# A change to a kernel

A Trainium2 kernel in Tile. Each change is traced through the code before it is run; then its result is given, and at the end why.

## The inputs

From the reference program:

~~~python
D_MODEL = 2048
BATCH = 1
SEQ = 256
DEPTH = 2
D_MIX = D_MODEL
HEAD_DIM = 128
D_ATTN = D_MIX // 2
D_GMLP = D_MIX - D_ATTN
N_HEADS = D_ATTN // HEAD_DIM
GMLP_GROUP = 128
N_GMLP_GROUPS = D_GMLP // GMLP_GROUP
CHUNK = 128
DILATED_PATTERNS = ((128, 1), (512, 4), (2048, 16))
BLK = 64
ROPE_THETA = 10000.0
D_FF = -(-(8 * D_MODEL) // (3 * 256)) * 256
D_IN = 3 * D_ATTN + 2 * D_GMLP
EPS = 1e-6
NEG = -1e30
kernel_name = "hybrid_dilated_attn_gmlp_encoder"
_drawn_inputs = setup_inputs
def setup_inputs(seed: int = 0) -> dict:
    key = jax.random.key(seed)
    ks = jax.random.split(key, 14)
    f32 = jnp.float32
    nrm = lambda k, shape, scale: jax.random.normal(k, shape, f32) * scale
    gain = lambda k, shape: 1.0 + 0.02 * jax.random.normal(k, shape, f32)
    return {
        "x": jax.random.normal(ks[0], (BATCH, SEQ, D_MODEL), f32),
        "norm1_g": gain(ks[1], (DEPTH, D_MODEL)),
        "w_in": nrm(ks[2], (DEPTH, D_MODEL, D_IN), D_MODEL ** -0.5),
        "gmlp_ln_g": gain(ks[3], (DEPTH, D_GMLP)),
        "w_spatial": nrm(ks[4], (DEPTH, N_GMLP_GROUPS, CHUNK, CHUNK), CHUNK ** -0.5),
        "b_spatial": gain(ks[5], (DEPTH, N_GMLP_GROUPS, CHUNK)),
        "mix_norm_attn_g": gain(ks[6], (DEPTH, D_ATTN)),
        "mix_norm_gmlp_g": gain(ks[7], (DEPTH, D_GMLP)),
        "w_out": nrm(ks[8], (DEPTH, D_MIX, D_MODEL), D_MIX ** -0.5),
        "norm2_g": gain(ks[9], (DEPTH, D_MODEL)),
        "w_gate": nrm(ks[10], (DEPTH, D_MODEL, D_FF), D_MODEL ** -0.5),
        "w_up": nrm(ks[11], (DEPTH, D_MODEL, D_FF), D_MODEL ** -0.5),
        "w_down": nrm(ks[12], (DEPTH, D_FF, D_MODEL), D_FF ** -0.5),
        "final_g": gain(ks[13], (D_MODEL,)),
    }
def setup_inputs(seed=0):
    import zlib
    import numpy as np
    out = dict(_drawn_inputs(seed))
    spreads = {}
    factors = {'gmlp_ln_g': 5.87,
     'b_spatial': 5.575,
     'mix_norm_attn_g': 3.695,
     'mix_norm_gmlp_g': 3.834,
     'norm2_g': 3.74,
     'final_g': 2.786}
    for name, (base, spread) in spreads.items():
        noise = np.random.default_rng([zlib.crc32(name.encode()), seed]).standard_normal(out[name].shape)
        drawn = base * np.exp(spread * noise) if base else spread * noise
        out[name] = __import__('jax').numpy.asarray(drawn.astype(out[name].dtype))
    for name, factor in factors.items():
        out[name] = (out[name] * factor).astype(out[name].dtype)
    return out
~~~

## The kernel

This version passes the check below.

~~~python
from contextlib import ExitStack
import concourse.bass as bass
import concourse.tile as tile
from concourse import mybir
from concourse._compat import with_exitstack
from concourse.masks import make_identity
F32 = mybir.dt.float32
F32R = mybir.dt.float32r
AF = mybir.ActivationFunctionType
ALU = mybir.AluOpType
AX = mybir.AxisListType
P = 128
D = 2048
SEQ = 256
DEPTH = 2
NT = SEQ // P
HD = 128
NH = 8
DA = NH * HD
DG = D - DA
NG = DG // P
DFF = 5632
DIN = 3 * DA + 2 * DG
NB = 512
KD = D // P
EPS = 1e-6
NEG = -1e30
SCALE = HD ** -0.5
KR = 4
GC = 2 * KD + 2 * 8
FF_PARTS = (4, 4, 3)
CH = 1024
KCH = {"tok": 2, "feat": 4}
LA_DMA = 3
LA_SPLIT = 3
START = 2
WARM = 4
PACE = 2
PACED = ("q", "k")
TAIL = 3
TERMS = ((0, 0), (0, 1), (1, 0))
W_IN = tuple(
    [("v", "tok", 2 * DA + i * NB, i) for i in range(2)]
    + [(what, "feat", c + m * 2 * P, m) for m in range(NH // 2) for what, c in (("q", 0), ("k", DA))]
    + [("gv", "tok", 3 * DA + DG + i * NB, i) for i in range(2)]
    + [("u", "tok", 3 * DA + i * NB, i) for i in range(2)]
)
def _units():
    for l in range(DEPTH):
        for what, form, col, idx in W_IN:
            yield l, "w_in", form, 0, KD, col, what, idx
        for what, row, kt in (("oa", 0, NH), ("og", DA, NG)):
            for m in range(KD // 2):
                yield l, "w_out", "feat", row, kt, m * 2 * P, what, m
        j0 = 0
        for i, nj in enumerate(FF_PARTS):
            for m in range(2 * j0, 2 * (j0 + nj)):
                yield l, "w_gate", "feat", 0, KD, m * 2 * P, "gate", m
                yield l, "w_up", "feat", 0, KD, m * 2 * P, "up", m
            form, width = ("feat", 2 * P) if l + 1 < DEPTH else ("tok", NB)
            for m in range(D // width):
                yield l, "w_down", form, j0 * NB, nj * KR, m * width, f"down{i}", m
            j0 += nj
@with_exitstack
def encoder_kernel(ctx: ExitStack, tc: tile.TileContext, x, w, ws, lng, cols, fg, cs, msk, out):
    nc = tc.nc
    PSUM = bass.MemoryType.PSUM
    cpool = ctx.enter_context(tc.tile_pool(name="const", bufs=1))
    xpool = ctx.enter_context(tc.tile_pool(name="x", bufs=5))
    hpool = ctx.enter_context(tc.tile_pool(name="h", bufs=4))
    mpool = ctx.enter_context(tc.tile_pool(name="mf", bufs=5))
    rawp = ctx.enter_context(tc.tile_pool(name="raw", bufs=4))
    hip = ctx.enter_context(tc.tile_pool(name="hi", bufs=4))
    lop = ctx.enter_context(tc.tile_pool(name="lo", bufs=4))
    s4p = ctx.enter_context(tc.tile_pool(name="s4", bufs=4))
    s2p = ctx.enter_context(tc.tile_pool(name="s2", bufs=2))
    smp = ctx.enter_context(tc.tile_pool(name="small", bufs=4))
    mmp = ctx.enter_context(tc.tile_pool(name="mm", bufs=2, space=PSUM))
    sdp = ctx.enter_context(tc.tile_pool(name="sd", bufs=4, space=PSUM))
    ctx.enter_context(tc.manual_schedule())
    ident = cpool.tile([P, P], F32, name="ident")
    make_identity(nc, ident)
    ones = cpool.tile([P, P], F32, name="ones")
    nc.vector.memset(ones, 1.0)
    mhalf = cpool.tile([P, 1], F32, name="mhalf")
    nc.vector.memset(mhalf, -0.5)
    early = cpool.tile([P, 1], F32, name="early")
    nc.scalar.activation(out=early, in_=ones[:, :1], func=AF.Copy)
    warm = sdp.tile([P, P], F32, tag="sd", name="warm")
    for _ in range(WARM):
        nc.tensor.matmul(warm, lhsT=ident, rhs=ident, start=True, stop=True)
    xt = [xpool.tile([P, KR, SEQ], F32, tag="x", name=f"xt_{b}") for b in range(KD // KR)]
    colt = cpool.tile([P, DEPTH * (GC + NG)], F32, name="colt")
    cst = cpool.tile([P, 2, SEQ], F32, name="cst")
    mskt = cpool.tile([P, NT, SEQ], F32, name="mskt")
    csr = cpool.tile([P, 2, SEQ], F32, name="csr")
    def load_x(k0, k1):
        b = k0 // KR
        nc.sync.dma_start(out=xt[b][:, k0 - b * KR:k1 - b * KR, :], in_=x[:, k0:k1, :])
    def xpair(m):
        return xt[m // 2][:, 2 * (m % 2):2 * (m % 2) + 2, :]
    def gcol(l, which, k):
        return colt[:, l * GC + {"n1": 0, "a": KD, "g": KD + 8, "n2": KD + 16}[which] + k:][:, 0:1]
    def bcol(l, g):
        c = DEPTH * GC + l * NG + g
        return colt[:, c:c + 1]
    tasks = []
    state = {"slot": 0, "seq": 0, "pace": 0}
    def spawn(gen, delay=0, cost=1, rank=1):
        state["seq"] += 1
        tasks.append([state["slot"] + delay, (rank, state["seq"]), gen, cost])
    def step(task):
        try:
            n = next(task[2])
            task[0] = state["slot"] + (n or 0)
        except StopIteration:
            tasks.remove(task)
    busy = lambda: units[chunks[state["slot"]][0]][6] in PACED
    def run_side(limit=2):
        done = 0
        for task in sorted(tasks, key=lambda z: z[1]):
            if done >= limit:
                break
            if task[0] <= state["slot"]:
                if task[3] > 1:
                    if state["slot"] < state["pace"]:
                        continue
                    state["pace"] = state["slot"] + (PACE if busy() else 1)
                step(task)
                done += task[3]
    def force(cond):
        while not cond():
            assert tasks, "nothing left to run"
            step(min(tasks, key=lambda z: (z[0], z[1])))
    class KTiles:
        def __init__(self, pool, tag, name):
            self.t = pool.tile([P, KR, 2, SEQ], F32R, tag=tag, name=name)
            self.ready = [False] * KR
        def part(self, hl, k, t):
            return self.t[:, k, hl, t * P:(t + 1) * P]
    def put_split(kt, k, src, g):
        hi = kt.t[:, k, 0, :]
        nc.scalar.activation(out=hi, in_=src, func=AF.Copy, scale=g)
        nc.vector.scalar_tensor_tensor(
            out=kt.t[:, k, 1, :], in0=src, scalar=g, in1=hi.bitcast(F32), op0=ALU.mult, op1=ALU.subtract
        )
        kt.ready[k] = True
    def put_split2(kt, k, src):
        hi = kt.t[:, k:k + 2, 0, :]
        nc.scalar.activation(out=hi, in_=src, func=AF.Copy)
        nc.vector.tensor_tensor(out=kt.t[:, k:k + 2, 1, :], in0=src, in1=hi.bitcast(F32), op=ALU.subtract)
        kt.ready[k] = kt.ready[k + 1] = True
    def split_evac(dst, src):
        hi, lo = (dst[:, i].rearrange("p a b -> p (a b)") for i in range(2))
        nc.scalar.activation(out=hi, in_=src, func=AF.Copy)
        nc.vector.tensor_tensor(out=lo, in0=src, in1=hi.bitcast(F32), op=ALU.subtract)
    def transposes(src, k, name):
        ps = sdp.tile([P, 2, NT, P], F32, tag="sd", name=name)
        for j in range(2):
            for t in range(NT):
                nc.tensor.transpose(ps[:, j, t, :], src[:, t, (k + j) * P:(k + j + 1) * P], ident)
        return ps
    def rstd_of(ss, n, name):
        r = smp.tile([P, NT], F32, tag="rstd", name=f"rstd_{name}", bufs=4)
        nc.vector.tensor_scalar(out=r, in0=ss, scalar1=1.0 / n, scalar2=EPS, op0=ALU.mult, op1=ALU.add)
        nc.gpsimd.tensor_tensor(out=r, in0=r, in1=mhalf.to_broadcast([P, NT]), op=ALU.pow)
        return r
    def rstd_over_features(sq, n, name):
        ps = sdp.tile([P, NT], F32, tag="sd", name=f"ss_{name}")
        for t in range(NT):
            nc.tensor.matmul(
                ps[:, t:t + 1], lhsT=sq[:, t * P:(t + 1) * P], rhs=ones[:, :1], start=True, stop=True
            )
        return rstd_of(ps, n, name)
    def to_row(r, name):
        diag = s2p.tile([P, NT, P], F32, tag="sm", name=f"diag_{name}")
        for t in range(NT):
            nc.vector.tensor_scalar(out=diag[:, t, :], in0=ident, scalar1=r[:, t:t + 1], scalar2=None, op0=ALU.mult)
        yield 1
        ps = sdp.tile([P, SEQ], F32, tag="sd", name=f"row_{name}")
        nc.tensor.matmul(ps, lhsT=ones, rhs=diag.rearrange("p t q -> p (t q)"), start=True, stop=True)
        row = smp.tile([P, SEQ], F32, tag="rb", name=f"rb_{name}", bufs=1)
        nc.scalar.activation(out=row, in_=ps, func=AF.Copy)
        return row
    class Norm:
        def __init__(self, l, which):
            self.l, self.which = l, which
            self.acc = s2p.tile([P, 2, SEQ], F32, tag="acc", name=f"acc_{which}_{l}", bufs=1)
            self.blocks = [None] * (KD // KR)
            self.n = 0
            self.rstd = self.rb = None
        def put(self, m):
            l, w = self.l, self.which
            b, k = divmod(2 * m, KR)
            if self.blocks[b] is None:
                self.blocks[b] = KTiles(hpool, "h", f"h_{w}_{l}_{b}")
            for j in range(2):
                put_split(self.blocks[b], k + j, xt[b][:, k + j, :], gcol(l, w, 2 * m + j))
        def square(self, m):
            assert m == self.n
            if m == 0:
                nc.scalar.activation(out=self.acc, in_=xpair(m), func=AF.Square)
            else:
                sq = s2p.tile([P, 2, SEQ], F32, tag="junk", name=f"sq_{self.which}_{self.l}_{m}", bufs=1)
                nc.scalar.activation(out=sq, in_=xpair(m), func=AF.Square)
                nc.gpsimd.tensor_tensor(out=self.acc, in0=self.acc, in1=sq, op=ALU.add)
            self.n += 1
        def finish(self):
            name = f"{self.which}_{self.l}"
            a0 = self.acc[:, 0, :]
            nc.vector.tensor_tensor(out=a0, in0=a0, in1=self.acc[:, 1, :], op=ALU.add)
            yield 1
            self.rstd = rstd_over_features(a0, D, name)
            yield 1
            self.rb = yield from to_row(self.rstd, name)
        def pair(self, m):
            self.square(m)
            yield 1
            self.put(m)
            if self.n == KD // 2:
                yield from self.finish()
        def early(self, m, wait):
            self.put(m)
            yield wait
            self.square(m)
            if self.n == KD // 2:
                yield 1
                yield from self.finish()
        def scale(self, t):
            force(lambda: self.rstd is not None)
            return self.rstd[:, t:t + 1]
        def row(self):
            force(lambda: self.rb is not None)
            return self.rb
        def lhs(self, k):
            force(lambda: self.blocks[k // KR] is not None and self.blocks[k // KR].ready[k % KR])
            return self.blocks[k // KR], k % KR
    class Mixer:
        def __init__(self, l, norm):
            self.l, self.norm = l, norm
            self.qk = {}
            self.done_heads = 0
            self.a = [None, None]
            self.g = [None, None]
            self.s2 = s2p.tile([P, SEQ], F32, tag="s2a", name=f"s2a_{l}", bufs=1)
            self.o = None
            self.ssg = smp.tile([P, NT, 2], F32, tag="ssg", name=f"ssg_{l}")
            self.v = [None, None]
            self.u = [None, None]
            self.gv = None
            self.csr = False
            self.gv_ready = False
        def load(self):
            l = self.l
            self.lng = s4p.tile([P, DG], F32, tag="s4", name=f"lng_{l}")
            self.ws = s4p.tile([P, NG, P], F32, tag="s4", name=f"ws_{l}")
            nc.sync.dma_start(out=self.ws, in_=ws[l])
            nc.sync.dma_start(out=self.lng, in_=lng[l:l + 1, :].to_broadcast([P, DG]))
            yield 0
        def rope(self, name, m, ps):
            s = s2p.tile([P, 2, SEQ], F32, tag="rp", name=f"s_{name}_{self.l}_{m}", bufs=3)
            nc.scalar.activation(out=s, in_=ps[:, :, SEQ:], func=AF.Copy)
            nc.vector.tensor_tensor(out=s, in0=ps[:, :, :SEQ], in1=s, op=ALU.add)
            spawn(self.turn(name, m, s), rank=0)
        def turn(self, name, m, s):
            while self.norm.rb is None:
                yield 1
            if not self.csr:
                nc.vector.tensor_tensor(
                    out=csr, in0=cst, in1=self.norm.rb.rearrange("p (a t) -> p a t", a=1).to_broadcast([P, 2, SEQ]), op=ALU.mult
                )
                self.csr = True
            a = s2p.tile([P, 2, SEQ], F32, tag="rp", name=f"ra_{name}_{self.l}_{m}", bufs=3)
            b = s2p.tile([P, 2, SEQ], F32, tag="rp", name=f"rb_{name}_{self.l}_{m}", bufs=3)
            cos, sin = csr[:, 0:1, :], csr[:, 1:2, :]
            nc.gpsimd.tensor_tensor(out=a, in0=s, in1=cos.to_broadcast([P, 2, SEQ]), op=ALU.mult)
            h = HD // 2
            for to, of in ((slice(0, h), slice(h, HD)), (slice(h, HD), slice(0, h))):
                nc.vector.tensor_tensor(out=b[to], in0=s[of], in1=sin[of].to_broadcast([h, 2, SEQ]), op=ALU.mult)
            yield 1
            nc.gpsimd.tensor_tensor(out=a, in0=a, in1=b, op=ALU.add)
            yield 1
            dst = s4p.tile([P, 2, 2, SEQ], F32R, tag="s4", name=f"{name}T_{self.l}_{m}")
            split_evac(dst, a.rearrange("p f t -> p (f t)"))
            self.qk[name, m] = dst
            if name == "k":
                for f in range(2):
                    spawn(self.head(2 * m + f), delay=2, cost=2)
        def value(self, half, ps):
            while self.norm.rstd is None:
                yield 1
            v = mpool.tile([P, 2, NT, NB], F32R, tag="mf", name=f"v_{self.l}_{half}")
            if half == 0:
                self.o = mpool.tile([P, NH, SEQ], F32, tag="mf", name=f"o_{self.l}")
            for t in range(NT):
                nc.scalar.activation(out=v[:, 0, t, :], in_=ps[:, t], func=AF.Copy, scale=self.norm.scale(t))
                nc.vector.scalar_tensor_tensor(
                    out=v[:, 1, t, :], in0=ps[:, t], scalar=self.norm.scale(t), in1=v[:, 0, t, :].bitcast(F32),
                    op0=ALU.mult, op1=ALU.subtract,
                )
                yield 1
            self.v[half] = v
        def head(self, h):
            l = self.l
            m, f = divmod(h, 2)
            half, hh = divmod(h, 4)
            q, k = self.qk["q", m], self.qk["k", m]
            sp = sdp.tile([P, NT, SEQ], F32, tag="sd", name=f"sp_{l}_{h}")
            for t in range(NT):
                for n, (a, b) in enumerate(TERMS):
                    nc.tensor.matmul(
                        sp[:, t, :], lhsT=q[:, a, f, t * P:(t + 1) * P], rhs=k[:, b, f, :],
                        start=(n == 0), stop=(n == len(TERMS) - 1),
                    )
            sm = s2p.tile([P, NT, SEQ], F32, tag="sm", name=f"sm_{l}_{h}")
            nc.vector.scalar_tensor_tensor(
                out=sm.rearrange("p t k -> p (t k)"), in0=sp.rearrange("p t k -> p (t k)"), scalar=SCALE,
                in1=mskt.rearrange("p t k -> p (t k)"), op0=ALU.mult, op1=ALU.add,
            )
            mx = smp.tile([P, NT], F32, tag="mx", name=f"mx_{l}_{h}")
            nc.vector.tensor_reduce(out=mx, in_=sm, axis=AX.X, op=ALU.max, negate=True)
            den = smp.tile([P, NT], F32, tag="den", name=f"den_{l}_{h}")
            for t in range(NT):
                nc.scalar.activation(
                    out=sm[:, t, :], in_=sm[:, t, :], func=AF.Exp, bias=mx[:, t:t + 1], accum_out=den[:, t:t + 1]
                )
            rden = smp.tile([P, NT], F32, tag="rden", name=f"rden_{l}_{h}")
            nc.vector.reciprocal(out=rden, in_=den)
            for t in range(NT):
                nc.vector.tensor_scalar(
                    out=sm[:, t, :], in0=sm[:, t, :], scalar1=rden[:, t:t + 1], scalar2=None, op0=ALU.mult
                )
            yield 3
            pt = sdp.tile([P, NT, NT, P], F32, tag="sd", name=f"ptp_{l}_{h}")
            for c in range(NT):
                for t in range(NT):
                    nc.tensor.transpose(pt[:, c, t, :], sm[:, t, c * P:(c + 1) * P], ident)
            pT = s2p.tile([P, 2, NT, SEQ], F32R, tag="pT", name=f"pT_{l}_{h}")
            split_evac(pT, pt.rearrange("p c t q -> p (c t q)"))
            yield 2
            while self.v[half] is None:
                yield 1
            v = self.v[half]
            op = sdp.tile([P, SEQ], F32, tag="sd", name=f"op_{l}_{h}")
            for c in range(NT):
                for n, (a, b) in enumerate(TERMS):
                    nc.tensor.matmul(
                        op, lhsT=v[:, a, c, hh * HD:(hh + 1) * HD], rhs=pT[:, b, c, :],
                        start=(c == 0 and n == 0), stop=(c == NT - 1 and n == len(TERMS) - 1),
                    )
            nc.scalar.activation(out=self.o[:, h, :], in_=op, func=AF.Copy, scale=gcol(l, "a", h))
            if self.done_heads == 0:
                nc.scalar.activation(out=self.s2, in_=op, func=AF.Square)
            else:
                sq = s2p.tile([P, SEQ], F32, tag="junk", name=f"sqa_{l}_{h}", bufs=1)
                nc.scalar.activation(out=sq, in_=op, func=AF.Square)
                nc.vector.tensor_tensor(out=self.s2, in0=self.s2, in1=sq, op=ALU.add)
            self.done_heads += 1
            if self.done_heads == NH:
                yield 2
                r = rstd_over_features(self.s2, DA, f"a_{l}")
                yield 1
                r = yield from to_row(r, f"a_{l}")
                for b in range(2):
                    self.a[b] = KTiles(mpool, "mf", f"a_{l}_{b}")
                    for k in range(0, KR, 2):
                        yield 1
                        src = self.o[:, b * KR + k:b * KR + k + 2, :]
                        nc.vector.tensor_tensor(
                            out=src, in0=src, in1=r.rearrange("p (a t) -> p a t", a=1).to_broadcast([P, 2, SEQ]), op=ALU.mult
                        )
                        put_split2(self.a[b], k, src)
        def gate_v(self, half, ps):
            if self.gv is None:
                self.gv = mpool.tile([P, NT, DG], F32, tag="mf", name=f"gv_{self.l}")
                self.bn = smp.tile([P, NT, 2, 6], F32, tag="bn", name=f"bn_{self.l}", bufs=1)
            for t in range(NT):
                dst = self.gv[:, t, half * NB:(half + 1) * NB]
                nc.scalar.activation(out=dst, in_=ps[:, t], func=AF.Gelu, scale=self.norm.scale(t))
                nc.vector.bn_stats(out=self.bn[:, t, half, :], in_=dst)
            if half == 1:
                spawn(self.layernorm())
        def layernorm(self):
            l = self.l
            mv = smp.tile([P, NT, 2], F32, tag="mv", name=f"mv_{l}", bufs=1)
            for t in range(NT):
                nc.vector.bn_aggr(out=mv[:, t, :], in_=self.bn[:, t])
            ve = smp.tile([P, NT], F32, tag="ve", name=f"ve_{l}", bufs=1)
            nc.vector.tensor_scalar(out=ve, in0=mv[:, :, 1], scalar1=EPS, scalar2=None, op0=ALU.add)
            r = smp.tile([P, NT], F32, tag="lnr", name=f"lnr_{l}", bufs=1)
            nc.gpsimd.tensor_tensor(out=r, in0=ve, in1=mhalf.to_broadcast([P, NT]), op=ALU.pow)
            yield 1
            for t in range(NT):
                nc.vector.tensor_scalar(
                    out=self.gv[:, t, :], in0=self.gv[:, t, :], scalar1=mv[:, t, 0:1], scalar2=r[:, t:t + 1],
                    op0=ALU.subtract, op1=ALU.mult,
                )
                nc.vector.tensor_tensor(out=self.gv[:, t, :], in0=self.gv[:, t, :], in1=self.lng, op=ALU.mult)
                yield 1
            yield 1
            self.gv_ready = True
        def gate_u(self, half, ps):
            u = s4p.tile([P, NT, NB], F32, tag="s4", name=f"u_{self.l}_{half}")
            for t in range(NT):
                nc.scalar.activation(out=u[:, t, :], in_=ps[:, t], func=AF.Gelu, scale=self.norm.scale(t))
            spawn(self.gating(half, u))
        def gating(self, half, u):
            l = self.l
            while not self.gv_ready:
                yield 1
            for g0 in (0, 2):
                mp = sdp.tile([P, 2, NT, P], F32, tag="sd", name=f"mix_{l}_{half}_{g0}")
                for j in range(2):
                    g = half * 4 + g0 + j
                    nc.tensor.matmul(
                        mp[:, j], lhsT=self.ws[:, g, :], rhs=self.gv[:, :, g * P:(g + 1) * P], start=True, stop=True
                    )
                for j in range(2):
                    g = half * 4 + g0 + j
                    uu = u[:, :, (g0 + j) * P:(g0 + j + 1) * P]
                    nc.vector.scalar_tensor_tensor(
                        out=uu, in0=mp[:, j], scalar=bcol(l, g), in1=uu, op0=ALU.add, op1=ALU.mult
                    )
                yield 1
            for t in range(NT):
                junk = s2p.tile([P, NB], F32, tag="junk", name=f"junkg_{l}_{half}_{t}", bufs=1)
                nc.scalar.activation(out=junk, in_=u[:, t, :], func=AF.Square, accum_out=self.ssg[:, t, half:half + 1])
            self.u[half] = u
            if half == 0:
                return
            tot = smp.tile([P, NT], F32, tag="totg", name=f"totg_{l}")
            nc.vector.tensor_tensor(out=tot, in0=self.ssg[:, :, 0], in1=self.ssg[:, :, 1], op=ALU.add)
            r = rstd_of(tot, DG, f"g_{l}")
            yield 1
            for b, u in enumerate(self.u):
                for t in range(NT):
                    nc.scalar.activation(out=u[:, t, :], in_=u[:, t, :], func=AF.Copy, scale=r[:, t:t + 1])
                yield 2
                kt = KTiles(mpool, "mf", f"g_{l}_{b}")
                self.g[b] = kt
                for k in (0, 2):
                    ps = transposes(u, k, f"tpg_{l}_{b}_{k}")
                    yield 1
                    for j in range(2):
                        put_split(kt, k + j, ps[:, j].rearrange("p t q -> p (t q)"), gcol(l, "g", b * KR + k + j))
        def lhs_a(self, k):
            force(lambda: self.a[k // KR] is not None and self.a[k // KR].ready[k % KR])
            return self.a[k // KR], k % KR
        def lhs_g(self, k):
            force(lambda: self.g[k // KR] is not None and self.g[k // KR].ready[k % KR])
            return self.g[k // KR], k % KR
    def add_halves(m, ps):
        xb = xpair(m)
        for i in range(2):
            nc.vector.tensor_tensor(out=xb, in0=ps[:, :, i * SEQ:(i + 1) * SEQ], in1=xb, op=ALU.add)
    class Ffn:
        def __init__(self, l, norm):
            self.l, self.norm = l, norm
            self.blocks = {}
            self.nat = None
        def scaled(self, what, m, ps):
            t = s4p.tile([P, 2, 2, SEQ], F32, tag="s4", name=f"{what}_{self.l}_{m}")
            rb = self.norm.row().rearrange("p (a t) -> p a t", a=1).to_broadcast([P, 4, SEQ])
            nc.vector.tensor_tensor(
                out=t.rearrange("p f a t -> p (f a) t"), in0=ps.rearrange("p f (a t) -> p (f a) t", a=2), in1=rb,
                op=ALU.mult,
            )
            return t
        def gate(self, m, ps):
            t = self.scaled("gt", m, ps)
            sil = s2p.tile([P, 2, SEQ], F32, tag="sm", name=f"sil_{self.l}_{m}")
            nc.vector.tensor_tensor(out=sil, in0=t[:, :, 0, :], in1=t[:, :, 1, :], op=ALU.add)
            nc.scalar.activation(out=sil, in_=sil, func=AF.Silu)
            self.sil = sil
        def up(self, m, ps):
            t = self.scaled("up", m, ps)
            ff = t[:, :, 0, :]
            nc.vector.tensor_tensor(out=ff, in0=ff, in1=t[:, :, 1, :], op=ALU.add)
            nc.vector.tensor_tensor(out=ff, in0=ff, in1=self.sil, op=ALU.mult)
            j, k = divmod(2 * m, KR)
            if j not in self.blocks:
                self.blocks[j] = KTiles(mpool, "mf", f"ff_{self.l}_{j}")
            put_split2(self.blocks[j], k, ff)
        def lhs(self, k):
            j = k // KR
            force(lambda: j in self.blocks and self.blocks[j].ready[k % KR])
            return self.blocks[j], k % KR
        def turn(self):
            self.nat = []
            for b in range(D // NB):
                nat = xpool.tile([P, NT, NB], F32, tag="x", name=f"xn_{b}")
                for t in range(NT):
                    ps = sdp.tile([P, KR, P], F32, tag="sd", name=f"tpx_{b}_{t}")
                    for k in range(KR):
                        nc.tensor.transpose(ps[:, k, :], xt[b][:, k, t * P:(t + 1) * P], ident)
                    yield 1
                    nc.scalar.activation(out=nat[:, t, :], in_=ps.rearrange("p k d -> p (k d)"), func=AF.Copy)
                self.nat.append(nat)
                yield 1
        def down(self, n, ps, ts=range(NT)):
            force(lambda: self.nat is not None and len(self.nat) > n)
            for t in ts:
                xb = self.nat[n][:, t, :]
                nc.vector.tensor_tensor(out=xb, in0=ps[:, t], in1=xb, op=ALU.add)
    class Final:
        def __init__(self, nat):
            self.nat = nat
            self.ss = smp.tile([P, NT, D // NB], F32, tag="ssx", name="ss_f", bufs=1)
            self.fg = hpool.tile([P, D], F32, tag="h", name="fg")
            nc.sync.dma_start(out=self.fg, in_=fg.to_broadcast([P, D]))
            self.pre = smp.tile([P, NT], F32, tag="pre", name="pre_f", bufs=1)
        def square(self, b, t):
            junk = s2p.tile([P, NB], F32, tag="junk", name=f"junk_f_{b}_{t}", bufs=1)
            nc.scalar.activation(
                out=junk, in_=self.nat[b][:, t, :], func=AF.Square, accum_out=self.ss[:, t, b:b + 1]
            )
        def block(self, b):
            for t in range(NT):
                self.square(b, t)
            for t in range(NT):
                xb = self.nat[b][:, t, :]
                nc.vector.tensor_tensor(out=xb, in0=xb, in1=self.fg[:, b * NB:(b + 1) * NB], op=ALU.mult)
            if b == D // NB - 2:
                tot = smp.tile([P, NT], F32, tag="tot", name="tot_f", bufs=1)
                nc.vector.tensor_reduce(out=tot, in_=self.ss[:, :, :b + 1], axis=AX.X, op=ALU.add)
                nc.vector.tensor_scalar(
                    out=self.pre, in0=tot, scalar1=1.0 / D, scalar2=EPS, op0=ALU.mult, op1=ALU.add
                )
            yield 0
        def last(self, t):
            n = D // NB - 1
            self.square(n, t)
            ms = smp.tile([P, 1], F32, tag="msf", name=f"ms_f_{t}", bufs=2)
            nc.vector.tensor_scalar(
                out=ms, in0=self.ss[:, t, n:n + 1], scalar1=1.0 / D, scalar2=self.pre[:, t:t + 1],
                op0=ALU.mult, op1=ALU.add,
            )
            r = smp.tile([P, 1], F32, tag="rf", name=f"r_f_{t}", bufs=2)
            nc.gpsimd.tensor_tensor(out=r, in0=ms, in1=mhalf, op=ALU.pow)
            for b in range(n + 1):
                sl = slice(b * NB, (b + 1) * NB)
                xb = self.nat[b][:, t, :]
                if b == n:
                    nc.vector.scalar_tensor_tensor(
                        out=xb, in0=xb, scalar=r, in1=self.fg[:, sl], op0=ALU.mult, op1=ALU.mult
                    )
                elif b == 1:
                    nc.scalar.activation(out=xb, in_=xb, func=AF.Copy, scale=r)
                else:
                    nc.vector.tensor_scalar(out=xb, in0=xb, scalar1=r, scalar2=None, op0=ALU.mult)
                nc.sync.dma_start(out=out[t * P:(t + 1) * P, sl], in_=xb)
    norms, mixers, ffns = {}, {}, {}
    final = None
    last_part = f"down{len(FF_PARTS) - 1}"
    def before(l, what, idx):
        nonlocal final
        if (what, idx) == ("v", 0):
            mixers[l] = Mixer(l, norms["n1", l])
        elif (what, idx) == ("gv", 1):
            spawn(mixers[l].load())
        elif (what, idx) == ("og", 0):
            norms["n2", l] = Norm(l, "n2")
        elif (what, idx) == ("gate", 0):
            ffns[l] = Ffn(l, norms["n2", l])
            if l + 1 == DEPTH:
                spawn(ffns[l].turn(), delay=8)
        elif (what, idx) == (last_part, 0):
            if l + 1 < DEPTH:
                norms["n1", l + 1] = Norm(l + 1, "n1")
            else:
                final = Final(ffns[l].nat)
    def lhs(l, what, idx, k):
        if what == "oa":
            return mixers[l].lhs_a(k)
        if what == "og":
            return mixers[l].lhs_g(k)
        if what in ("gate", "up"):
            return norms["n2", l].lhs(k)
        if what.startswith("down"):
            return ffns[l].lhs(sum(FF_PARTS[:int(what[4:])]) * KR + k)
        return norms["n1", l].lhs(k)
    def done(l, what, idx, ps, ts=range(NT)):
        if what in ("q", "k"):
            mixers[l].rope(what, idx, ps)
        elif what == "v":
            spawn(mixers[l].value(idx, ps), rank=0)
        elif what == "gv":
            mixers[l].gate_v(idx, ps)
        elif what == "u":
            mixers[l].gate_u(idx, ps)
        elif what in ("oa", "og"):
            add_halves(idx, ps)
            if what == "og":
                spawn(norms["n2", l].pair(idx), delay=1)
        elif what == "gate":
            ffns[l].gate(idx, ps)
        elif what == "up":
            ffns[l].up(idx, ps)
        elif l + 1 < DEPTH:
            add_halves(idx, ps)
            if what == last_part:
                spawn(norms["n1", l + 1].pair(idx), delay=1)
        else:
            ffns[l].down(idx, ps, ts)
            if what == last_part:
                if idx < D // NB - 1:
                    spawn(final.block(idx), delay=2)
                else:
                    for t in ts:
                        final.last(t)
    units = list(_units())
    chunks = [(u, k) for u, un in enumerate(units) for k in range(0, un[4], KCH[un[2]])]
    raw_t, hl_t = {}, {}
    pos = {"dma": 0, "split": 0}
    def dma_to(i):
        while pos["dma"] <= min(i, len(chunks) // 2 - 1):
            r = pos["dma"]
            t = rawp.tile([P, 2, CH], F32, tag="raw", name=f"raw_{r}")
            if r < START:
                for c in range(2):
                    nc.sync.dma_start(out=t[:, c], in_=w[r, :, c])
                    if r == 0 and c == 0:
                        load_x(2, KR)
            else:
                nc.sync.dma_start(out=t, in_=w[r])
            raw_t[r] = t
            pos["dma"] += 1
    def split_to(i):
        while pos["split"] <= min(i, len(chunks) - 1):
            c = pos["split"]
            src = raw_t[c // 2][:, c % 2]
            hi = hip.tile([P, CH], F32R, tag="hi", name=f"hi_{c}")
            lo = lop.tile([P, CH], F32R, tag="lo", name=f"lo_{c}")
            pieces = 2 if c == 0 else 1
            for p in range(pieces):
                sl = slice(p * CH // pieces, (p + 1) * CH // pieces)
                nc.scalar.activation(out=hi[:, sl], in_=src[:, sl], func=AF.Copy)
                nc.vector.tensor_tensor(out=lo[:, sl], in0=src[:, sl], in1=hi[:, sl].bitcast(F32), op=ALU.subtract)
            kc = KCH[units[chunks[c][0]][2]]
            hl_t[c] = tuple(z.rearrange("p (k n) -> p k n", k=kc) for z in (hi, lo))
            if c % 2:
                del raw_t[c // 2]
            pos["split"] += 1
    norms["n1", 0] = Norm(0, "n1")
    load_x(0, 2)
    nc.sync.dma_start(out=colt, in_=cols)
    for b in range(KD // KR):
        dma_to(b)
        if b + 1 < KD // KR:
            load_x((b + 1) * KR, (b + 2) * KR)
    nc.sync.dma_start(out=cst, in_=cs)
    nc.sync.dma_start(out=mskt, in_=msk)
    first = [norms["n1", 0].early(m, 5) for m in range(KD // 2)]
    next(first[0])
    split_to(0)
    next(first[1])
    for m, gen in enumerate(first):
        spawn(gen, delay=m + 3 if m < 2 else m - 2)
    ps, ready = None, []
    for i, (u, k0) in enumerate(chunks):
        state["slot"] = i
        l, _, form, _, kt, _, what, idx = units[u]
        dma_to(i // 2 + LA_DMA)
        split_to(i + min(LA_SPLIT, 1 + i // 2))
        if k0 == 0:
            before(l, what, idx)
            ps = mmp.tile([P, 2, NB], F32, tag="mm", name=f"mm_{u}")
            bank = [ps, mmp.tile([P, 2, NB], F32, tag="mm", name="mm_end") if u + 1 == len(units) else ps]
        acts = [lhs(l, what, idx, k0 + j) for j in range(KCH[form])]
        ready.append((k0, acts, hl_t.pop(i)))
        if i + 1 < len(chunks) and i >= len(chunks) - TAIL:
            continue
        for t in range(2):
            for k1, acts, wt in ready:
                for j, (a, ka) in enumerate(acts):
                    k = k1 + j
                    if form == "tok":
                        for n, (hl, wl) in enumerate(TERMS):
                            nc.tensor.matmul(
                                bank[t][:, t], lhsT=a.part(hl, ka, t), rhs=wt[wl][:, j, :],
                                start=(k == 0 and n == 0), stop=(k == kt - 1 and n == len(TERMS) - 1),
                            )
                        continue
                    lo_first = k == kt - 1
                    for wl in (1, 0) if lo_first else (0, 1):
                        nc.tensor.matmul(
                            ps[:, t, :SEQ if wl else 2 * SEQ], lhsT=wt[wl][:, j, t * P:(t + 1) * P],
                            rhs=a.t[:, ka, 0, :] if wl else a.t[:, ka].rearrange("p a t -> p (a t)"),
                            start=(k == 0 and wl == 0), stop=(lo_first and wl == 0),
                        )
            if i + 1 == len(chunks):
                done(l, what, idx, bank[t], (t,))
        ready.clear()
        if k0 + KCH[form] == kt and i + 1 < len(chunks):
            done(l, what, idx, ps)
        run_side()
    force(lambda: not tasks)
_NAMES = ["x", "w", "ws", "lng", "cols", "fg", "cs", "msk"]
def _stream(np, weights):
    parts = []
    for l, name, form, row, kt, col, _, _ in _units():
        kc = KCH[form]
        n = CH // kc
        a = weights[name][l, row:row + kt * P, col:col + n].reshape(kt // kc, kc, P, n)
        parts.append(a.transpose(0, 2, 1, 3).reshape(kt // kc, P, CH))
    a = np.concatenate(parts)
    return a.reshape(len(a) // 2, 2, P, CH).transpose(0, 2, 1, 3)
def _constants(np):
    pos = np.arange(SEQ, dtype=np.float32)
    inv = np.float32(10000.0) ** (-np.arange(0, HD, 2, dtype=np.float32) / np.float32(HD))
    ang = (pos[:, None] * inv[None, :].astype(np.float32)).astype(np.float32)
    cos, sin = np.cos(ang), np.sin(ang)
    cs = np.stack([np.concatenate([cos, cos], 1).T, np.concatenate([sin, -sin], 1).T], 1).astype(np.float32)
    i = np.arange(SEQ)
    d = i[None, :] - i[:, None]
    count = np.zeros((SEQ, SEQ), np.int64)
    for window, dil in ((128, 1), (512, 4), (2048, 16)):
        side = window // (2 * dil)
        count += (d % dil == 0) & (np.abs(d) // dil <= side)
    m = np.where(count > 0, np.log(np.maximum(count, 1)), NEG).astype(np.float32)
    m = m.reshape(NT, P, SEQ).transpose(1, 0, 2)
    return np.ascontiguousarray(cs), np.ascontiguousarray(m)
def kernel(x, norm1_g, w_in, gmlp_ln_g, w_spatial, b_spatial, mix_norm_attn_g, mix_norm_gmlp_g, w_out,
           norm2_g, w_gate, w_up, w_down, final_g):
    import numpy as np
    import concourse.bacc as bacc
    from concourse.bass_utils import run_bass_kernel_spmd
    f = lambda a: np.asarray(a)
    x, w_spatial, final_g = f(x), f(w_spatial), f(final_g)
    per = [np.concatenate([f(g)[l].reshape(-1, P).T for g in (norm1_g, mix_norm_attn_g, mix_norm_gmlp_g, norm2_g)], 1)
           for l in range(DEPTH)]
    per += [f(b_spatial)[l].T for l in range(DEPTH)]
    cs, msk = _constants(np)
    data = {
        "x": x.reshape(SEQ, KD, P).transpose(2, 1, 0),
        "w": _stream(np, {"w_in": f(w_in), "w_out": f(w_out), "w_gate": f(w_gate), "w_up": f(w_up), "w_down": f(w_down)}),
        "ws": w_spatial.transpose(0, 3, 1, 2),
        "lng": f(gmlp_ln_g),
        "cols": np.concatenate(per, 1),
        "fg": final_g.reshape(1, D),
        "cs": cs,
        "msk": msk,
    }
    nc = bacc.Bacc("TRN2", target_bir_lowering=False, num_devices=1)
    arrays, args = {}, []
    for name in _NAMES:
        a = np.ascontiguousarray(data[name])
        arrays[f"in_{name}"] = a
        args.append(nc.dram_tensor(f"in_{name}", a.shape, mybir.dt.from_np(a.dtype), kind="ExternalInput").ap())
    args.append(nc.dram_tensor("out_0", (SEQ, D), F32, kind="ExternalOutput").ap())
    with tile.TileContext(nc) as tc:
        encoder_kernel(tc, *args)
    r = run_bass_kernel_spmd(nc, [arrays], core_ids=[0])
    return r.results[0]["out_0"].reshape(1, SEQ, D)
~~~

## The check

Each version is built for the chip and then run in the instruction-level simulator with its race detector on. The run must end, and the outputs must be finite and agree with the reference within bounds. A version can fail by a data race, a semaphore race, a deadlock, NaN or inf, wrong values, a read of memory that it has not written, or a refusal by the build. The simulator fills memory that was never written with NaN and refuses most reads of bytes that still belong to an earlier tile. Tile gives a tile its slot at its first write; tiles of one tag take their slots in the order in which the code first writes them, while other ready work may be reordered; a deadlock over slots is found when the kernel is built.

## Change 1, to the kernel above

~~~diff
--- before.py
+++ after.py
@@ -35,7 +35,7 @@
 LA_SPLIT = 3
 START = 2
 WARM = 4
-PACE = 2
+PACE = 1
 PACED = ("q", "k")
 TAIL = 3
 TERMS = ((0, 0), (0, 1), (1, 0))
~~~

### Trace

1. The diff has one hunk: `PACE = 2` becomes `PACE = 1`. It alters no shape, operand or bank. It is read only in `run_side`: `state["pace"] = state["slot"] + (PACE if busy() else 1)`, for tasks with cost above 1. Only `spawn(self.head(2 * m + f), delay=2, cost=2)` has that cost. What moves is mainly the emission slot of head steps, touching among others the tags `sd`, `sm`, `pT`, `junk`, and the release times of `s4` and `mf`.

2. Slots of layer 0. Tok units take 16/2 = 8 chunks, feat units 16/4 = 4. v0 is 0-7, v1 8-15, q0 16-19, k0 20-23, q1 24-27, k1 28-31, and so on to k3 44-47. Then gv is 48-63, u 64-79, and `oa` starts at 80. No head exists before k0 is turned, so everything up to there is emitted as before.

3. First trip. k0 is done at 23; `turn` (rank 0) steps at 23, 24, 25 once `rb` exists, and spawns heads 0 and 1 for slot 27. At 27 the turn of q1 costs 1, so `done >= limit` is not met and head 0 runs its first step; pace becomes 28. Head 1 runs at 28 (previously 29). `yield 3` gives head 0 its second step at 30 and head 1 at 31; `yield 2` gives third steps at 32 and 33. Each head step adds 2 to `done`, so there is still at most one per slot.

4. Middle trip. k1 is done at 31, turned at 31, 32, 33, so heads 2 and 3 start at 35 and 36. Second steps fall at 38 and 39, third at 40 and 41. Each period is eight slots with six head steps. No backlog builds, whereas pace 2 allowed only four in eight.

5. Could `sm` (2 buffers) deadlock? That would need the `sm` of head h+2 written, in code order, before the transposes of head h: the Vector queue would wait for transposes emitted behind matmuls which need later splits. `sm_0_2` is first written at 35; the readers `nc.tensor.transpose(pt[:, c, t, :], sm[:, t, ...` of head 0 are emitted at 30. `sm_0_3` at 36 follows head 1's at 31. The release always precedes the claim, so this closes.

6. `pT` (2 buffers): written at 30 and 31, last read at 32 and 33, next written at 38. Does the third step stall on `while self.v[half] is None`? `value` for v1 is spawned at 15 with rank 0 and takes a few slots after `rstd`; head 4, its first user, reaches that line at 48. Head 0 needs v0, spawned at 7. The norm work is older and unaffected, so this closes too.

7. `sd` (4 buffers): `sp`, `pt` and `op` each have their writer and every reader inside one step, so no extra tile stays open across a yield. Every PSUM tile is at most 2 KiB, one bank, and the pool plus `mm` remain eight banks. `junk` (`sqa`, 1 buffer) is likewise written and read in one step.

8. `s4` (4 buffers): the q2 destination is first written at 37 and needs q0, last read by head 1 at 28. k2's, at 41, needs k0, same reader. `ws` and `lng` load at slot 56 over q2 and k2, last read by head 5 at 44. `u_0` at 71 replaces q3, last read by head 7 at 52. All releases are earlier than under pace 2.

9. Last trip. k3 is turned at 47 to 49, heads 6 and 7 start at 51 and 52, where `busy()` is false anyway. Third steps are at 56 and 57, so `done_heads == NH` holds at 57. Then sums at 59, `diag` at 60 (`sm_6`, `sm_7` read by 55), `rb_a` at 61 over the norm row, whose only reader was the `csr` product. `a` tiles are written from 62 to 65.

10. `mf` (5 buffers) order: v0, v1, o (at 32), gv (at 55), a_0 (62), then a_1 (64) over v0, last read by head 3 at 41. g tiles come after slot 71, over v1, o or gv, whose reads are then emitted. Does o still follow v1? v1 is written soon after 15, so the order does not flip.

11. Values: heads still finish 0 to 7, so `s2` sums in the same order, and `self.done_heads == 0` is still head 0. `csr` is rewritten in layer 1 only after all layer 0 turns, which are rank 0 and untouched. Cross-engine ordering is generated from tile accesses and does not rest on pacing. Layer 1 repeats the same offsets.

12. Forecast: the version should pass. The riskiest access is the write of `sm` for head h+2; `yield 3` with the eight-slot spacing of k units places the transposes of head h first. What remains is a norm finishing late enough to bunch turns, which would precede the heads in either version.

Verdict before the run: it passes the check (chance of passing: 95 in 100).

### Result

The version passed the check.

## Why change 1 passed

A near version deadlocked:

~~~text
DeadlockException: Deadlock detected!
Tile qT_0_3_1299 (needed by I-1300, InstActivation from kernel.py::155) is waiting for a slot of tag 's4' of pool 's4' (bufs=4); all of that tag's slots are held by kT_0_1_962, kT_0_2_1191, qT_0_1_857, qT_0_2_1086.
Tile raw_28_1435 (needed by I-1436, InstDMACopy from kernel.py::625) is waiting for a slot of tag 'raw' of pool 'raw' (bufs=4); all of that tag's slots are held by raw_24_1194, raw_25_1255, raw_26_1320, raw_27_1370.
If the tiles on a line above must be live at the same time, raise bufs= for their tag or give some of them another tag.
  line 751, in kernel: with tile.TileContext(nc) as tc:
~~~

From that version to this one:

~~~diff
--- before.py
+++ after.py
@@ -36,5 +36,5 @@
 START = 2
 WARM = 4
-PACE = 3
+PACE = 1
 PACED = ("q", "k")
 TAIL = 3
~~~

Tag `s4` has four slots. They hold a q and a k tile for each of two head pairs, so writing `qT_0_3` needs the slot of `qT_0_1`, which is freed only after the first steps of heads 2 and 3. The q3 unit ends at slot 43 and its turn writes the tile at 45.

With `PACE = 1`, those head steps are emitted at 35 and 36, nine slots ahead.

With `PACE = 3`, `state["pace"] = state["slot"] + (PACE if busy() else 1)` gives one head step every three slots, and the sort puts older heads first. Head 0 takes 27, 30 and 33, and head 1 takes 36, 39 and 42. Head 2 can start only at 45, after the rank-0 turn has already issued the split of q3.

That matches the message: `qT_0_3_1299` waits while `qT_0_1`, `kT_0_1`, `qT_0_2` and `kT_0_2` hold all of `s4`. The blocked Activation copy stands before the heads that would free a slot. Head 3, which also reads `qT_0_1`, can start only at 49, behind the matmuls of chunk 49, whose weight split is emitted at slot 46, after that copy and on the same engine. The wait of `raw_28_1435` is likely the same block reaching the weight stream.

The rule that a claim must not stand ahead of last reads that wait for it or for work queued behind it comes from the code and the message. With 2, the recount puts head 3 at 41, still before 45.

On a chip. No chip run of this version is shown, and a pass in the simulator leaves that open.

The trace in hindsight. The forecast was right. Steps 3, 4 and 8 decided it: the head slots and the absence of a backlog. Step 8 lists the `s4` claims of q2 and k2 but skips q3 at 45 over `qT_0_1` (last read by head 3 at 36) and k3 at 49, the kind the near version died on.

Step 8, "`ws` and `lng` load at slot 56": the task is spawned there, but heads 6 and 7 use up the limit at 56 and 57, so it runs at 58. Step 7, "Every PSUM tile is at most 2 KiB, one bank": an `mm` tile is [P, 2, 512] fp32, 4 KiB, two banks. Step 12, "The riskiest access is the write of `sm`": the near version shows it to be the `s4` claim of q3.

The pass settles the slot order for this pacing.

To carry over. When a change alters only how often side tasks are emitted, list every claim of each small tag by slot, the last units included, and check that the previous holder's last reader is emitted earlier.
